# A change to a kernel

A Trainium2 kernel in raw Bass. Each change is traced through the code before it is run; then its result is given, and at the end why.

## The inputs

From the reference program:

~~~python
D_MODEL = 1024
BATCH = 1
SEQ = 256
DEPTH = 2
DEC_BATCH = 8
DEC_SEQ = 4
PAST_LEN = 1024
PAGE_SIZE = 128
N_EVEN = (DEPTH + 1) // 2
N_ODD = DEPTH // 2
EPS = 1e-6
D_A = D_MODEL // 2
CONV_A_WIDTH = 31
GDN_HEADS = 4
GDN_DK = 128
GDN_DV = 128
GDN_CONV = 4
GDN_CHUNK = 64
QKV_W = GDN_HEADS * (2 * GDN_DK + GDN_DV)
IN_AB = 2 * D_A + QKV_W + GDN_HEADS * GDN_DV + 2 * GDN_HEADS
C_PATTERNS = ((128, 1), (512, 4), (2048, 16))
N_GROUPS = len(C_PATTERNS)
C_HEADS = 8
C_HD = D_MODEL // C_HEADS
ROT_DIM = C_HD // 4
ROPE_THETA = 500000.0
ATT_BLOCK = 128
IN_C = 3 * N_GROUPS * C_HEADS * C_HD
PEER_HEADS = 8
N_KEYS = 128
N_EXPERTS = N_KEYS * N_KEYS
PEER_TOPK = 16
PEER_DKEY = 128
PEER_HALF = PEER_DKEY // 2
PEER_BLOCK = 128
PLE_DIM = 256
kernel_name = 'hybrid_conv_delta_dilated_peer_decode_step'
~~~

The reference program's inputs, by name, type and shape:

~~~text
x_prompt: float32 [1, 256, 1024]
x_sample: float32 [8, 4, 1024]
state_conv_a: float32 [1, 8, 30, 512]
state_conv_qkv: float32 [1, 8, 3, 1536]
state_delta: float32 [1, 8, 4, 128, 128]
cache_kv_w128: float32 [1, 8, 128, 2, 8, 128]
cache_kv_w512: float32 [1, 8, 512, 2, 8, 128]
cache_kv_w2048: float32 [1, 8, 1024, 2, 8, 128]
p_prompt: float32 [2, 1, 256, 256]
p_sample: float32 [2, 8, 4, 256]
norm_mix: float32 [2, 1024]
norm_ffn: float32 [2, 1024]
norm_ple: float32 [2, 1024]
norm_final: float32 [1024]
w_in_ab: float32 [1, 1024, 3080]
conv_a_w: float32 [1, 31, 512]
conv_a_b: float32 [1, 512]
ln_a_g: float32 [1, 512]
ln_a_b: float32 [1, 512]
conv_qkv_w: float32 [1, 4, 1536]
a_log: float32 [1, 4]
dt_bias: float32 [1, 4]
gdn_norm_g: float32 [1, 128]
w_out_ab: float32 [1, 1024, 1024]
w_in_c: float32 [1, 1024, 9216]
w_out_c: float32 [1, 1024, 1024]
peer_wq: float32 [2, 1024, 1024]
peer_keys: float32 [2, 8, 2, 128, 64]
peer_u: float32 [2, 16384, 1024]
peer_v: float32 [2, 16384, 1024]
ple_gate: float32 [2, 1024, 1024]
ple_proj: float32 [2, 256, 1024]
~~~

## The kernel

This version passes the check below. Parts that the changes do not touch are left out, as marked.

~~~python
from contextlib import ExitStack
from itertools import chain
import numpy as np
import concourse.bass as bass
from concourse import mybir
F32 = mybir.dt.float32
U32 = mybir.dt.uint32
ALU = mybir.AluOpType
ACT = mybir.ActivationFunctionType
AX_X = mybir.AxisListType.X
D = 1024
KC = D // 128
SEQ, DEC_B, DEC_T = 256, 8, 4
# ... lines 14 to 47 left out
class Phase:
# ... lines 49 to 56 left out
    def sb(self, name, shape, dt=F32):
        return self.ctx.enter_context(self.nc.sbuf_tensor(f"{self.name}_{name}", shape, dt))
    def ps(self, name, shape):
        return self.ctx.enter_context(self.nc.psum_tensor(f"{self.name}_{name}", shape, F32))
# ... lines 61 to 112 left out
def first_norm_phase(nc, K, T, hT, ahead):
    x, xs, h, hs, ident = K["x"], K["xs"], K["h"], K["hs"], K["ident"]
    with ExitStack() as ctx:
        P = Phase(nc, ctx, "n0")
        gain, gain_s, four = P.sb("gain", [128, D]), P.sb("gain_s", [128, 256]), P.sb("four", [128, 128])
        st = P.sb("st", [128, 3, 4])
        pt = [P.ps(f"pt{t}", [128, D]) for t in range(2)] + [P.ps("pt2", [128, 512])]
        p_sum = P.ps("p_sum", [128, 512])
# ... lines 121 to 125 left out
        with nc.Block() as block:
            @block.sync
            def _(sp):
# ... lines 129 to 134 left out
                sp.dma_start(gain[:], broadcast_rows(T["norm_mix"][0:1, :], D)).then_inc(gain_in, 16)
# ... lines 136 to 143 left out
            def _(dve):
# ... lines 145 to 154 left out
                ch.step(V.tensor_scalar(st[:, 0:2, 1:2], st[:, 0:2, 0:1], 1.0 / D, EPS, ALU.mult, ALU.add))
                dve.wait_ge(sum_ready, 1)
                ch(V.tensor_scalar(st[:, 2, 1:2], p_sum[:, 0:1], 1.0 / D, EPS, ALU.mult, ALU.add))
# ... lines 158 to 182 left out
            def _(act):
                act.wait_ge(x_in[1], 16)
                nc.scalar.activation(h[:, 1, :], x[:, 1, :], ACT.Square, accum_out=st[:, 1, 0:1]).then_inc(square_done, 1)
                act.wait_ge(mean_ready, 1)
                nc.scalar.activation(st[:, :, 2:3], st[:, :, 1:2], ACT.Sqrt).then_inc(root_ready, 1)
                act.wait_ge(cols_ready, 1)
                nc.scalar.activation(hT[:, :, 0:128], pt[0][:].rearrange("q (k c) -> q k c", k=KC), ACT.Copy)
                act.wait_ge(cols_ready, 3)
                for half in range(2):
                    nc.scalar.activation(hT[:].rearrange("p (j e) n -> p e j n", e=2)[:, half, :, SEQ:],
                                         pt[2][:, half * 128:half * 128 + 128].rearrange("p (j n) -> p j n", j=4),
                                         ACT.Copy)
QC = [4, 5, 6, 7, 0, 1, 2, 3, 8, 9, 10, 11]
AB_COLUMNS = [4, 0, 5, 1, 6, 2, 7, 3] + [8 + n for n in QC] + [20, 21, 22, 23]
def conv_delta_phase(nc, K, T, wring, w_in, w_out_in, mixT, rolls, states_stored):
    x, h, hT, ident = K["x"], K["h"], K["hT"], K["ident"]
    JOBS_A = [(kind, c) for c in range(4) for kind in ("gate", "value")]
    JOBS_A += [("qkv", i) for i in range(12)] + [("out", c) for c in range(4)]
    FIRST_QKV, FIRST_OUT = 8, 20
    LEVELS = (6, 6, 2)
    UPDATE_AT = (4, 6, 6, 4)
    GATES, CROSS, CHAIN = 0, 10, 24
    level_key = lambda lev: 12 + 2 * lev
    class Lanes:
        def __init__(self, lanes):
            self.heads = [[next(lane), i, lane] for i, lane in enumerate(lanes)]
        def run(self, limit=None):
            while self.heads:
                first = min(self.heads, key=lambda e: e[:2])
                if limit is not None and first[0] >= limit:
                    return
                first[0] = next(first[2], None)
                if first[0] is None:
                    self.heads.remove(first)
    with ExitStack() as ctx:
        P = Phase(nc, ctx, "mix0")
# ... lines 219 to 232 left out
        ca = mixT[:, 0:4, :]
# ... lines 234 to 250 left out
        Lm = lambda t, lev: first_lm[:, t, lev] if lev < 2 else later_lm[:, t, lev - 2]
        windows = P.sb("windows", [128, DEC_B, DEC_T, CAW])
        R, R_s = P.sb("solved", [128, 2, 4, 2, 128]), P.sb("solved_s", [128, 2, 128])
        S0 = P.sb("S_sample", [128, DEC_B, 4, 128])
        kd, kd_s = P.sb("k_decay", [128, 2, 4, 128]), P.sb("k_decay_s", [128, 128])
        qe = P.sb("q_exp", [128, 2, 4, 128])
        qz, wz = P.sb("q_wide_s", [128, DEC_B, 4, 32]), P.sb("w_wide_s", [128, DEC_B, 4, 32])
        M = conv[:].rearrange("p c n -> p (c n)")[:, 0:1536].rearrange("p (m h n) -> p m h n", m=3, h=GH)
        S = P.sb("S", [128, 4, 4, 128])
        u_s, vs, os_ = P.sb("u_s", [128, 128]), P.sb("v_new_s", [128, 128]), P.sb("o_s", [128, 128])
        og = conv[:].rearrange("p c n -> p (c n)")[:, 1536:1536 + 4 * NTOK].rearrange("p (h n) -> p h n", h=GH)
        banks = P.ps("banks", [128, 4096])
        bank = [banks[:, i * 512:(i + 1) * 512] for i in range(8)]
        heads = [b.rearrange("q (h c) -> q h c", h=4) for b in bank]
        low = [b[:, 0:256].rearrange("q (h c) -> q h c", h=4) for b in bank]
        high = [b[:, 256:512].rearrange("q (h c) -> q h c", h=4) for b in bank]
        cross_of = [b.rearrange("q (h s c) -> q h s c", h=4, s=2) for b in bank]
        G = lambda k: cst[:, k * 128:k * 128 + 128]
        sum_to, sum_all, sum_to_s, sum_all_s = (G(k) for k in range(4))
        mask_s = [G(4), G(5)]
        C = lambda k: cst[:, 768 + k * CHUNK:832 + k * CHUNK]
        incl, mask, id64 = C(0), [C(1 + lev) for lev in range(6)], C(7)
        first_in, q_in, a_in, delta_in, state_in = (
            P.sem(n) for n in ("first_in", "q_in", "a_in", "delta_in", "state_in"))
# ... lines 275 to 283 left out
        sig_done, glu_done, gate_done, ca_ready, mean_ready, centred, spare_ready, var_ready, ln_args, ln_root, ya_ready, ya_done = (
            P.sem(n) for n in ("sig_done", "glu_done", "gate_done", "ca_ready", "mean_ready", "centred", "spare_ready",
                               "var_ready", "ln_args", "ln_root", "ya_ready", "ya_done"))
# ... lines 287 to 294 left out
        cleared, qz_done, wS_ready, vs_done, os_ready, os_copied, oT_ready, vm_done, s_update, s_added = (
            P.sem(n) for n in ("cleared", "qz_done", "wS_ready", "vs_done", "os_ready", "os_copied", "oT_ready",
                               "vm_done", "s_update", "s_added"))
# ... lines 298 to 303 left out
        acc_of = lambda j: bank[6 + j % 2][:, 0:NTOK]
        wpiece = wring[:].rearrange("p c k n -> p (c k n)").rearrange("p (s k n) -> p s k n", s=4, k=KC)
        spare = lambda c: (sig if c < 2 else sqs)[:, c % 2, :]
# ... lines 307 to 314 left out
        with nc.Block() as block:
            @block.sync
            def _(sp):
                late = list(rolls)
# ... lines 319 to 336 left out
                for s in range(4, 12):
                    sp.wait_ge(col_ready, 2 * (s - 3))
                    sp.dma_start(wpiece[:, s % 4], T["w_ab"][:, s]).then_inc(w_in[s % 4], 16)
# ... lines 340 to 347 left out
            def _(pe):
                mm = nc.tensor.matmul
                def column(j):
                    s = j // 2
                    if j % 2 == 0:
                        pe.wait_ge(w_in[s % 4], 16 * (s // 4 + 1))
# ... lines 354 to 365 left out
                def sums(i):
# ... lines 367 to 372 left out
                    mm(bank[0][0:8, 0:NTOK], win[:, 7 - m:15 - m], sqs[:, i % 2, :], start=(i == 0), stop=(i == 7)
                       ).then_inc(sum_step, 1)
                def widen(i):
# ... lines 376 to 379 left out
                    mm(bank[1 + i % 5][:, 0:NTOK], over(ident[0:8, m], 1, 128), rs[:], start=True, stop=True
                       ).then_inc(wide_ready, 1)
                def tile(t):
                    a, b, o = bank[2 * t], bank[2 * t + 1], TILES[t][0]
# ... lines 384 to 435 left out
                    yield CHAIN
                    pe.wait_ge(xx_done[t], 6)
                    pe.wait_ge(rv_done[t], 1)
                    for hd in range(GH):
                        for c in range(2):
                            r = half(c)
                            last = mm(bank[2 * t + hd // 2][r, hd % 2 * 256:hd % 2 * 256 + 256], XX[r, t, 0, hd, :],
                                      R[r, t, hd, :, :], start=True, stop=True)
                    last.then_inc(solved[t], 1)
                def samples():
                    a, b = bank[4], bank[5]
# ... lines 447 to 495 left out
                    nc.tensor.transpose(bank[6][:, 0:128], os_[:], ident[:]).then_inc(oT_ready, 1)
                    for hd in range(GH):
                        r = slice(32 * hd, 32 * hd + 32)
                        yield (23.2, CHAIN + 1.7, CHAIN + 5.5, CHAIN + 8.5)[hd]
# ... lines 500 to 504 left out
                        elif hd == 2:
                            pe.wait_ge(s_added, 2)
                        else:
                            pe.wait_ge(s_added, 3)
                            pe.wait_ge(m_done, 3)
                            pe.wait_ge(q_done, 2)
                        for hf in range(2):
                            last = mm(bank[UPDATE_AT[hd] + hf], kd_s[r, :], vm[r, hf * 4:hf * 4 + 4, :],
                                      start=True, stop=True)
                        last.then_inc(s_update, 1)
                def columns():
                    key = CROSS + 1.5
                    for j in (21, 22, 23):
                        steps = column(j)
                        yield key
                        if j == 22:
                            pe.wait_ge(tail_q_out, 1)
                        if j == 23:
                            pe.wait_ge(tail_q_out, 3)
                            pe.wait_ge(tail_a_out, 1)
                        for _ in range(KC):
                            yield key
                            next(steps)
                            key += 0.5
                        for _ in steps:
                            pass
                def branch():
                    yield 20.6
                    pe.wait_ge(gate_done, 3)
                    pe.wait_ge(ca_ready, 1)
                    for c in range(4):
                        last = mm(bank[6][:, 0:NTOK], ones[:], ca[:, c, :], start=(c == 0), stop=(c == 3))
                    last.then_inc(mean_ready, 1)
                    yield 21.6
                    pe.wait_ge(centred, 4)
                    for c in range(4):
                        pe.wait_ge(spare_ready, c + 1)
                        last = mm(bank[6][:, 0:NTOK], ones[:], spare(c), start=(c == 0), stop=(c == 3))
                    last.then_inc(var_ready, 1)
                def tails():
                    for part, key, at in ((0, 13.2, 6), (1, 16.4, 7), (2, 18.6, 7)):
                        yield key
                        if part == 0:
                            pe.wait_ge(last_q_ready, 2)
                            pe.wait_ge(gate_done, 1)
                        elif part == 1:
                            pe.wait_ge(gate_done, 2)
                        else:
                            pe.wait_ge(tail_a_out, 1)
                        for c in range(4):
                            last = nc.tensor.transpose(bank[at][0:27, c * 128:c * 128 + 128],
                                                       last_q[:, 4 * part + c, :], ident[:])
                        last.then_inc(tail_q_ready, 1)
                        if part == 1:
                            yield 17.6
                            pe.wait_ge(last_a_ready, 2)
                            pe.wait_ge(tail_q_out, 2)
                            for c in range(4):
                                last = nc.tensor.transpose(bank[7][0:62, c * 128:c * 128 + 128], last_a[:, c, :], ident[:])
                            last.then_inc(tail_a_ready, 1)
# ... lines 565 to 594 left out
                def main():
                    yield CHAIN + 1
# ... lines 597 to 602 left out
                    pe.wait_ge(s_added, 1)
# ... lines 604 to 606 left out
                    yield CHAIN + 2
# ... lines 608 to 612 left out
                    yield CHAIN + 3
# ... lines 614 to 617 left out
                    yield CHAIN + 4
# ... lines 619 to 626 left out
                    yield CHAIN + 5
# ... lines 628 to 631 left out
                    for part in range(2):
                        yield CHAIN + 6 + part
# ... lines 634 to 638 left out
                        for hd in range(GH):
                            last = mm(bank[0][0:8, cols], win[:, 7 - hd:15 - hd], sqr[:, hd, cols], start=(hd == 0),
                                      stop=(hd == GH - 1))
                        last.then_inc(osum_ready, 1)
                    yield CHAIN + 8
                    pe.wait_ge(m_done, 3)
                    carry(3, 2)
                    yield CHAIN + 9
                    pe.wait_ge(orecip_done, 1)
                    pe.wait_ge(og_done, 1)
                    for hd in range(GH):
                        last = mm(heads[1][:, hd, :], over(ident[0:8, hd], 1, 128), rs[:, 0:128], start=True, stop=True)
                    last.then_inc(owide_ready, 1)
                    yield CHAIN + 10
                    pe.wait_ge(orecip_done, 2)
                    pe.wait_ge(og_done, 2)
                    pe.wait_ge(state_out, 4)
                    for hd in range(GH):
# ... lines 657 to 662 stand in the diff
                for t, (o, p) in enumerate(TILES[0:2]):
                    for k in range(KC):
                        mm(bank[0][0:p, t * 8:t * 8 + 8], hT[:, k, o:o + p], wab[:, k, :], start=(k == 0), stop=(k == KC - 1))
                for k in range(KC):
                    for hd in range(GH):
# ... lines 668 to 674 stand in the diff
                lanes.run(CROSS)
                for j in range(6, 11):
                    whole(j)
                for j in range(11, 19):
                    whole(j)
                    sums(j - 11)
                whole(19)
                whole(20)
                for i in range(8):
                    widen(i)
                lanes.run()
            @block.scalar
            def _(act):
                ch = Chain(act, act_steps)
                A = nc.scalar.activation
                def take(i):
                    ci, acc = QC[i], acc_of(FIRST_QKV + i)
# ... lines 692 to 694 left out
                    ch.step(A(pq[:, ci, 3:], acc[:, 0:SEQ], ACT.Copy))
                    ch.settle()
                    A(sq[:, ci, :, 3:], acc[:, SEQ:].rearrange("p (b t) -> p b t", b=DEC_B), ACT.Copy
# ... lines 698 to 706 left out
                def exps(t):
# ... lines 708 to 713 left out
                    else:
                        A(eg_s[:], bank[5][:, 0:128], ACT.Exp)
# ... lines 716 to 721 left out
                def gate_out(c):
                    act.wait_ge(col_ready, FIRST_OUT + c + 1)
                    A(mixT[:, 4 + c, :], acc_of(FIRST_OUT + c), ACT.Silu).then_inc(gate_done, 1)
                def tile(t):
                    for lev in range(1, 6):
                        yield level_key(lev) + 0.5
                        act.wait_ge(p_ready[t], lev + 1)
                        A(P1[:, t], low[2 * t], ACT.Copy).then_inc(p_copied[t], 1)
                    yield CHAIN + 0.5
                    act.wait_ge(solved[t], 1)
                    A(R[:, t, 2:4], bank[2 * t + 1].rearrange("p (h s n) -> p h s n", h=2, s=2), ACT.Copy
                      ).then_inc(uw_done[t], 1)
# ... lines 734 to 740 left out
                def samples():
                    yield 23.35
                    act.wait_ge(oT_ready, 1)
                    A(sqr[:, :, SEQ:], bank[6][:, 0:128].rearrange("p (h n) -> p h n", h=GH), ACT.Square
                      ).then_inc(sqr_s_done, 1)
                def branch():
                    yield 21.2
                    for c in range(4):
                        act.wait_ge(centred, c + 1)
                        A(spare(c), ca[:, c, :], ACT.Square).then_inc(spare_ready, 1)
                    yield 22.2
                    act.wait_ge(ln_args, 1)
                    A(mean, mean, ACT.Sqrt).then_inc(ln_root, 1)
                    yield CHAIN + 2.7
                    act.wait_ge(ya_ready, 1)
                    for c in range(4):
                        A(ca[:, c, :], ca[:, c, :], ACT.Silu, scale=wa[:, c, 32:33], bias=wa[:, c, 33:34]).then_inc(ya_done, 1)
                    yield CHAIN + 4.7
                    A(gt[0:8, 0, 0:1], scale8[:], ACT.Sqrt)
                def tails():
                    yield 12.95
                    A(last_a[:, :, 0:30], pa[:, :, SEQ:SEQ + 30], ACT.Copy).then_inc(last_a_ready, 1)
                    A(last_a[:, :, 30:62].rearrange("p c (b t) -> p c b t", b=DEC_B),
                      sa[:, :, :, 30:34], ACT.Copy).then_inc(last_a_ready, 1)
                    for part, key, at in ((0, 13.7, 6), (1, 16.7, 7), (2, 19.1, 7)):
                        yield key
                        act.wait_ge(tail_q_ready, part + 1)
                        A(tail_q[:, part * 512:part * 512 + 512], bank[at][0:27, :], ACT.Copy).then_inc(tail_q_out, 1)
                        if part == 1:
                            yield 18.1
                            act.wait_ge(tail_a_ready, 1)
                            A(tail_a, bank[7][0:62, :], ACT.Copy).then_inc(tail_a_out, 1)
                def main():
                    for n, at in ((0, 0), (1, 2), (2, 0)):
                        yield CHAIN + 1.5 + n
                        act.wait_ge(state_ready, n + 1)
                        A(S[:, n], heads[at], ACT.Copy).then_inc(state_out, 1)
                    for part, at in ((0, 1), (1, 3)):
                        yield CHAIN + 4.5 + part
                        act.wait_ge(o_ready, part + 1)
                        A(sqr[:, :, part * 128:part * 128 + 128].rearrange("p h (c n) -> p c h n", c=2),
                          bank[at].rearrange("p (c h n) -> p c h n", c=2, h=GH), ACT.Square).then_inc(sqr_done, 1)
                    for part in range(2):
                        yield CHAIN + 7 + part
                        act.wait_ge(oargs_done, part + 1)
                        A(rs[:, PART[part]], rs[:, PART[part]], ACT.Sqrt).then_inc(oroot_done, 1)
                    yield CHAIN + 9
                    act.wait_ge(state_ready, 4)
                    A(S[:, 3], heads[2], ACT.Copy).then_inc(state_out, 1)
# ... lines 790 to 810 left out
                Lanes([tile(0), tile(1), main(), gates(), samples(), branch(), tails()]).run()
                act.wait_ge(ya_done, 4)
            @block.gpsimd
            def _(pool):
# ... lines 815 to 857 left out
                pool.dma_start(wring[:, 0], T["w_out0"][:, 0]).then_inc(w_out_in[0], 16)
                pool.wait_ge(col_ready, 24)
                pool.dma_start(wring[:, 1], T["w_out0"][:, 1]).then_inc(w_out_in[1], 16)
# ... lines 861 to 866 left out
                for h in range(GH):
                    pool.wait_ge(s_added, h + 1)
                    pool.dma_start(T["out_delta_s"][0][:, h].rearrange("b k v -> k b v"), S0[:, :, h, :]
                                   ).then_inc(states_stored, 16)
                pool.wait_ge(state_out, 4)
                pool.dma_start(T["out_delta_p"][0, 0].rearrange("h k v -> k h v"), S[:, 3]).then_inc(states_stored, 16)
            @block.vector
            def _(dve):
# ... lines 875 to 896 left out
                def glu(c):
                    dve.wait_ge(col_ready, 2 * c + 2)
                    dve.wait_ge(sig_done, c + 1)
                    acc, s = acc_of(2 * c + 1), sig[:, c % 2, :]
                    ch.step(TT(pa[:, c, 30:], acc[:, 0:SEQ], s[:, 0:SEQ], ALU.mult))
                    ch.step(TT(sa[:, c, :, 30:], acc[:, SEQ:].rearrange("p (b t) -> p b t", b=DEC_B),
# ... lines 903 to 934 left out
                def normalize(i):
                    dve.wait_ge(wide_ready, i + 1)
                    dve.wait_ge(silu_done, i + 1)
                    TT(conv[:, QC[i], :], conv[:, QC[i], :], bank[1 + i % 5][:, 0:NTOK], ALU.mult).then_inc(norm_done, 1)
                def tile(t):
                    o = TILES[t][0]
                    a, b = bank[2 * t], heads[2 * t + 1]
# ... lines 942 to 988 left out
                    yield CHAIN + 0.5
                    dve.wait_ge(solved[t], 1)
                    V.tensor_copy(R[:, t, 0:2], a.rearrange("p (h s n) -> p h s n", h=2, s=2)).then_inc(uw_done[t], 1)
                def samples():
                    a, b = bank[4], bank[5]
# ... lines 994 to 1044 left out
                    for h in range(GH):
                        if h == 1:
                            yield CHAIN + 0.9
# ... lines 1048 to 1052 left out
                            STT(out=og[:, :, SEQ:], in0=bank[6][:, 0:128].rearrange("p (h n) -> p h n", h=GH), scalar=gn[:, 0:1],
                                in1=mixT[:, 4:8, SEQ:], op0=ALU.mult, op1=ALU.mult).then_inc(og_s_done, 1)
                        yield (23.7, CHAIN + 4, CHAIN + 6.7, CHAIN + 11.7)[h]
# ... lines 1056 to 1060 left out
                        last.then_inc(s_added, 1)
                def branch():
                    key = level_key(0) + 0.6
                    yield key
                    for _ in convolve(11):
                        yield key
                    step = (20.3 - key) / len(taps)
                    while taps:
                        key += step
                        yield key
                        tap()
                    yield 20.4
                    ch.settle()
                    dve.wait_ge(samples_done, 4)
                    dve.sem_inc(ca_ready, 1)
                    yield 20.9
                    dve.wait_ge(mean_ready, 1)
                    for c in range(4):
                        STT(out=ca[:, c, :], in0=bank[6][:, 0:NTOK], scalar=-1.0 / D_A, in1=ca[:, c, :],
                            op0=ALU.mult, op1=ALU.add).then_inc(centred, 1)
                    yield 21.9
                    dve.wait_ge(var_ready, 1)
                    TS(mean, bank[6][:, 0:NTOK], 1.0 / D_A, EPS, ALU.mult, ALU.add).then_inc(ln_args, 1)
                    yield 22.55
                    dve.wait_ge(ln_root, 1)
                    ch(V.reciprocal(mean, mean))
                    yield CHAIN + 3.6
                    dve.wait_ge(centred, 4)
                    for c in range(4):
                        ch.step(TT(ca[:, c, :], ca[:, c, :], mean, ALU.mult))
                    ch.settle()
                    dve.sem_inc(ya_ready, 1)
# ... lines 1093 to 1099 left out
                def main():
                    yield CHAIN + 1
# ... lines 1102 to 1108 left out
                    yield CHAIN + 2.5
# ... lines 1110 to 1116 left out
                    yield CHAIN + 3.5
                    dve.wait_ge(q_ready, 2)
                    TT(qe[:, 1, :, half(0)], qe[:, 1, :, half(0)], low[4], ALU.subtract).then_inc(q_done, 1)
                    for part, at in ((0, 1), (1, 3)):
                        yield CHAIN + 4.6 + part
# ... lines 1122 to 1124 left out
                        for c in range(2):
                            cols = slice(part * 128 + c * CHUNK, part * 128 + (c + 1) * CHUNK)
                            last = STT(out=og[:, :, cols], in0=(low, high)[c][at], scalar=gn[:, 0:1],
                                       in1=mixT[:, 4:8, cols], op0=ALU.mult, op1=ALU.mult)
# ... lines 1129 to 1132 left out
                    for part in range(2):
                        yield CHAIN + 6.5 + part
                        dve.wait_ge(osum_ready, part + 1)
                        TS(rs[:, PART[part]], bank[0][0:8, PART[part]], 1.0 / GD, EPS, ALU.mult, ALU.add).then_inc(oargs_done, 1)
                    for part in range(2):
                        yield CHAIN + (7.4, 8.9)[part]
                        dve.wait_ge(oroot_done, part + 1)
                        V.reciprocal(rs[:, PART[part]], rs[:, PART[part]]).then_inc(orecip_done, 1)
                    for part in range(2):
                        yield CHAIN + 10.5 + part
                        dve.wait_ge(owide_ready, part + 1)
                        dve.wait_ge(og_done, part + 1)
                        if part:
                            dve.wait_ge(og_s_done, 1)
                            wide = banks[:, 0:2048].rearrange("p (a n) -> p a n", a=2)[:, :, 0:320].rearrange(
                                "p a (h n) -> p a h n", h=2)
                            pair = lambda ap: ap.rearrange("p (a h) n -> p a h n", a=2)
                            ch.step(TT(pair(mixT[:, 4:8, PART[1]]), pair(og[:, :, PART[1]]), wide, ALU.mult))
                        else:
                            ch.step(TT(mixT[:, 4:8, PART[0]], og[:, :, PART[0]], heads[1], ALU.mult))
# ... lines 1153 to 1158 left out
                for t in range(2):
                    ch.step(V.tensor_copy(ab[:, t, :], bank[0][:, t * 8:t * 8 + 8]))
                ch.step(V.tensor_copy(ab[:, 2, :].rearrange("p (a h) -> p a h", h=4)[:, :, 0], bank[0][:, 16:18]))
# ... lines 1162 to 1175 left out
                lanes = Lanes([tile(0), tile(1), samples(), main(), branch()])
                lanes.run(CROSS)
# ... lines 1178 to 1182 left out
                TS(rs[:], bank[0][0:8, 0:NTOK], 1.0, EPS, ALU.mult, ALU.add).then_inc(eps_done, 1)
# ... lines 1184 to 1192 left out
                lanes.run()
RING = 10
PAIR = 2 * TOPK
DIAGS = 4
PAIRS = [(g, hp) for g in (0, 1) for hp in range(PH // 2)] + [(2, 0)]
N_SLOTS = len(PAIRS) * PAIR
FIRST = (0, 4 * PAIR, 8 * PAIR)
LAST = (4 * PAIR - 1, 8 * PAIR - 1, N_SLOTS - 1)
QUERY_AT = {1: 4, 3: 5, 5: 6, 7: 7, **{12 + 8 * i: 8 + i for i in range(PH)}}
NORMS = [("ffn", 0), ("ffn", 2), ("ffn", 1), ("ple", 0), ("next", 0), ("ple", 1), ("next", 1), ("ple", 2), ("next", 2)]
def rest(n):
    for _ in range(n):
        yield
def tail_phase(nc, K, T, layer, wring, following, w_out_there=None, copies=(), states_stored=None):
    x, xs, h, hs, hT, mixT, ident = (K[n] for n in ("x", "xs", "h", "hs", "hT", "mixT", "ident"))
    last_layer = layer == DEPTH - 1
    table = T[f"peer_uv{layer}"]
    group_of = lambda n: PAIRS[n // PAIR][0]
    at = {which: i for i, which in enumerate(NORMS)}
    turned = [which for which in NORMS if which[0] != "next" or not last_layer]
    turn_at = {which: i for i, which in enumerate(turned)}
    with ExitStack() as ctx:
        P = Phase(nc, ctx, f"tail{layer}")
        four, iota = P.sb("four", [128, 128]), P.sb("iota", [128, 16])
        qT, keysT = P.sb("qT", [128, PH, NTOK]), P.sb("keysT", [128, PH, NKEY])
# ... lines 1218 to 1228 left out
        st = P.sb("stats", [128, len(NORMS), 4])
        gain_a, gain_b, gain_s = P.sb("gain_a", [128, D]), P.sb("gain_b", [128, D]), P.sb("gain_s", [128, 3, 256])
        w_big = P.sb("w_big", [128, 2 * KC * 512])
        pT, sg = P.sb("pT", [128, 2, NTOK]), P.sb("gate_ple", [128, 2, 512])
        ring = P.sb("ring", [128, RING - 4, 2 * D])
        flat = wring[:].rearrange("p c k n -> p (c k n)")
        home = {6: 2, 7: 3, 8: 0, 9: 1}
        slot = lambda r: flat[:, home[r] * 2 * D:(home[r] + 1) * 2 * D] if r in home else ring[:, r, :]
# ... lines 1237 to 1244 stand in the diff
        landed = [P.sem(f"landed{r}") for r in range(RING)]
        gain_in, gain_s_in, four_in, next_in, const_in, ple_in, w_emb_in, hs_in, stored = (
            P.sem(n) for n in ("gain_in", "gain_s_in", "four_in", "next_in", "const_in", "ple_in", "w_emb_in", "hs_in", "stored"))
        added, part_ready, sum_ready, mean_ready, root_ready, rows_ready, cols_ready, hT_ready = (
            P.sem(n) for n in ("added", "part_ready", "sum_ready", "mean_ready", "root_ready", "rows_ready",
                               "cols_ready", "hT_ready"))
        o_ready, q_ready, q_copied, score_ready, exp_ready, dot_ready, diag_ready, slot_done = (
            P.sem(n) for n in ("o_ready", "q_ready", "q_copied", "score_ready", "exp_ready", "dot_ready",
# ... lines 1253 to 1256 left out
        first_score = lambda i, c: (ps if i else acc[1])[:, c * 512:c * 512 + NKEY]
        queries = [(n, 0, 128) for n in range(PH)] + [(n, 128, NTOK) for n in range(PH)]
        gate_at = {(0, 0): 0, (0, 1): 1, (1, 0): 2, (1, 1): 3, (2, 0): 4}
        def gate_psum(g, c):
            if g == 2:
                return sp2[:, 0:256], acc[0][:, 512:768]
            return (sp2[:, 0:512], sp2[:, 512:1024]) if c == 0 else (acc[g][:, 0:512], acc[g][:, 512:1024])
        mark, exp_after = {}, {}
        with nc.Block() as block:
            @block.vector
            def _(dve):
# ... lines 1268 to 1279 left out
                def mean(kind, g):
# ... lines 1281 to 1284 left out
                    else:
                        dve.wait_ge(sum_ready, 1 + ("ffn", "ple", "next").index(kind))
                        src = ps[:, 0:1]
                    V.tensor_scalar(st[:, q, 1:2], src, 1.0 / D, EPS, ALU.mult, ALU.add).then_inc(mean_ready, 1)
# ... lines 1289 to 1306 left out
                def add_out(g, c):
                    if g < 2:
                        cols = slice(c * 512, (c + 1) * 512)
                        dve.wait_ge(o_ready, 1 + 3 * g + c)
                        ch.step(V.tensor_tensor(x[:, g, cols], x[:, g, cols], acc[g][:, cols], ALU.add))
                    else:
                        dve.wait_ge(o_ready, 3)
                        ch.step(V.tensor_tensor(xs[:], xs[:], sp2[:, 0:256], ALU.add))
                def add_experts(g):
                    dve.wait_ge(slot_done, LAST[g] + 1)
                    if g < 2:
                        ch.step(V.tensor_tensor(x[:, g, :], x[:, g, :], acc[g][:], ALU.add))
                    else:
                        ch.step(V.tensor_tensor(xs[:], xs[:], acc[0][:, 0:256], ALU.add))
# ... lines 1321 to 1328 left out
                def search(j):
                    s = lambda m: ps[:, score_at(m)]
# ... lines 1331 to 1471 left out
                def dot_product(n):
# ... lines 1473 to 1476 left out
                    u = slot(r)[:, 0:D]
# ... lines 1478 to 1546 left out
            def _(act):
# ... lines 1548 to 1553 left out
                def copy_columns(kind, g):
                    act.wait_ge(cols_ready, turn_at[kind, g] + 1)
                    if g < 2:
                        src = (acc[g] if kind == "ffn" else sp2)[:].rearrange("q (k c) -> q k c", k=KC)
                        A(hT[:, :, g * 128:g * 128 + 128], src, ACT.Copy).then_inc(hT_ready, 1)
                    else:
                        src = sp2[:, 512:768].rearrange("p (e j n) -> p e j n", e=2, j=4)
# ... lines 1561 to 1563 left out
                def copy_query(i):
                    n, lo, hi = queries[i]
                    act.wait_ge(q_ready, i + 1)
                    A(qT[:, n, lo:hi], sp2[:, i % 2 * 512:i % 2 * 512 + hi - lo], ACT.Copy).then_inc(q_copied, 1)
# ... lines 1568 to 1645 left out
            def _(pe):
                mm = nc.tensor.matmul
                def project_out(g, c):
                    if g == 2:
                        for k in range(KC):
                            for j in range(4):
                                last = mm(sp2[32 * j:32 * j + 32, 0:256], mixT[:, k, SEQ:NTOK],
                                          wring[:, j // 2, k, j % 2 * 256:j % 2 * 256 + 256],
                                          start=(k == 0), stop=(k == KC - 1))
# ... lines 1655 to 1661 stand in the diff
                def spread_sum(kind):
                    pe.wait_ge(part_ready, 1 + ("ffn", "ple", "next").index(kind))
                    mm(ps[:, 0:1], four[:], st[:, at[kind, 2], 0:1], start=True, stop=True).then_inc(sum_ready, 1)
                def turn(kind, g):
                    pe.wait_ge(rows_ready, at[kind, g] + 1)
                    if kind == "ffn":
                        dst = acc[g] if g < 2 else sp2
                        if g == 2:
                            pe.wait_ge(q_copied, 2)
                    else:
                        dst = sp2
# ... lines 1673 to 1685 left out
                def query(i):
# ... lines 1687 to 1691 left out
                    for k in range(KC):
                        last = mm(sp2[:, i % 2 * 512:i % 2 * 512 + hi - lo], w_query[:, n, k, :], hT[:, k, lo:hi],
# ... lines 1694 to 1705 left out
                def scores(j):
# ... lines 1707 to 1710 left out
                    for m in range(4):
                        r = slice(m % 2 * 64, m % 2 * 64 + 64)
                        for quad in range(1 if g < 2 else 4):
                            head = (hp if g < 2 else quad) * 2 + m // 2
                            q = slice(0, 128) if g < 2 else slice(quad * 32, quad * 32 + 32)
                            last = mm(ps[q, score_at(m)], qT[r, head, o:o + p], keysT[r, head, :],
                                      start=True, stop=True)
                    last.then_inc(score_ready, 1)
                def weighted_sum(n):
                    g = group_of(n)
                    v = slot(n % RING)[:, D:2 * D]
# ... lines 1722 to 1727 left out
                    if g < 2:
                        for c in range(2):
                            last = mm(acc[g][:, c * 512:(c + 1) * 512], diag[:, n % DIAGS, :],
                                      v[:, c * 512:(c + 1) * 512], start=first, stop=final)
                    else:
                        for j in range(4):
                            last = mm(acc[0][32 * j:32 * j + 32, 0:256], diag[:, n % DIAGS, 0:32],
# ... lines 1735 to 1813 left out
            def _(sp):
                if not w_out_there:
                    for c in range(2):
                        sp.dma_start(wring[:, c], T[f"w_out{layer}"][:, c]).then_inc(w_out_in[c], 16)
                sp.dma_start(gain_a[:], broadcast_rows(T["norm_ffn"][layer:layer + 1, :], D)).then_inc(gain_in, 16)
                sp.dma_start(w_query[:, 0:2], T[f"w_query{layer}"][:, 0:2]).then_inc(w_query_in[0], 16)
                sp.dma_start(four[:], T["c_four"]).then_inc(four_in, 16)
                sp.dma_start(gain_s[:], T["gain_s"][3 * layer + 1:3 * layer + 4].rearrange("a p n -> p a n")
                             ).then_inc(gain_s_in, 16)
                sp.dma_start(keysT[:], T[f"keysT{layer}"]).then_inc(const_in, 16)
                sp.dma_start(iota[:], T["c_iota"]).then_inc(const_in, 16)
                for c in range(1, 4):
                    sp.dma_start(w_query[:, 2 * c:2 * c + 2], T[f"w_query{layer}"][:, 2 * c:2 * c + 2]
                                 ).then_inc(w_query_in[c], 16)
                sp.dma_start(gain_b[:], broadcast_rows(T["norm_ple"][layer:layer + 1, :], D)).then_inc(ple_in, 16)
                sp.dma_start(pT[:], T[f"pT{layer}"]).then_inc(ple_in, 16)
                for to, frm, done in copies:
                    sp.dma_start(to, frm).then_inc(done, 16)
                sp.wait_ge(o_ready, 5)
                sp.dma_start(w_emb, T[f"w_emb{layer}"][:, 0]).then_inc(w_emb_in, 16)
# ... lines 1834 to 1840 left out
                sp.dma_start(gain_a[:], broadcast_rows(next_gain, D)).then_inc(next_in, 16)
                sp.wait_ge(q_ready, len(queries))
                for c in range(2):
                    sp.dma_start(w_gate[:, c], T[f"w_gate{layer}"][:, c]).then_inc(w_gate_in[c], 16)
# ... lines 1845 to 1853 left out
                for c, (to, frm, there) in enumerate(following):
# ... lines 1855 to 1858 left out
            def _(pool):
                if states_stored is not None:
                    pool.wait_ge(states_stored, 16 * (GH + 1))
# ... lines 1862 to 1883 left out
LATE = 6
HEAD = (4, 0)
# ... lines 1886 to 1889 left out
def dilated_phase(nc, K, T, wring, w_in, mixT, w_out_in, late_out):
    hT, h, ident = K["hT"], K["h"], K["ident"]
# ... lines 1892 to 1901 left out
    with ExitStack() as ctx:
        P = Phase(nc, ctx, "mix1")
# ... lines 1904 to 1917 left out
        acc = P.ps("acc", [128, 1024])
        turned, scores_p, units_p, wide = (P.ps("turned", [128, 512]), P.ps("scores_p", [128, 1024]),
                                           P.ps("units_p", [128, 512]), P.ps("wide", [128, 1024]))
# ... lines 1921 to 1933 left out
        acc_of = lambda n: acc[:, n % 2 * 512:n % 2 * 512 + 512]
        u_of = lambda half, n: 8 * half + n
        parts = lambda half, n: sum(1 + UNITS[i % 8][1] for i in range(u_of(half, n)))
        def scores_of(half, n):
            return acc if half and n % 2 else scores_p
# ... lines 1939 to 1950 left out
        with nc.Block() as block:
            @block.tensor
            def _(pe):
                mm = nc.tensor.matmul
                def job(n, side):
                    c, t = JOBS[n]
                    o, p = TILES[t]
                    w = wring[:, c % 2]
                    if t == 0:
                        pe.wait_ge(w_in[c % 2], 16 * (c // 2 + 1))
# ... lines 1961 to 2260 left out
            def _(act):
# ... lines 2262 to 2322 left out
                def sample_close(half):
# ... lines 2324 to 2329 left out
                    A(mixT[:, half * HH:half * HH + HH, SEQ:NTOK].rearrange("p j (b t) -> p b j t", b=DEC_B),
# ... lines 2331 to 2345 left out
                def take_out(half, n):
# ... lines 2347 to 2349 left out
                    A(mixT[:, half * HH + j, it * 128:it * 128 + 128], out_of(half, n), ACT.Copy).then_inc(out_done, 1)
# ... lines 2351 to 2407 left out
            def _(sp):
# ... lines 2409 to 2443 left out
                def copies(n):
# ... lines 2445 to 2447 left out
                copies(len(late) - sum(BESIDE.values()))
                for c in range(18):
# ... lines 2450 to 2452 left out
                    if c < 16:
                        sp.dma_start(wring[:, c % 2], T["w_qkv"][:, c + 2]).then_inc(w_in[c % 2], 16)
                    else:
                        sp.dma_start(wring[:, c % 2], T["w_out1"][:, c % 2]).then_inc(w_out_in[c % 2], 16)
                    if c == 17:
                        store(3 * c + 2)
                    copies(BESIDE.get(c, 0))
# ... lines 2460 to 2477 left out
OUTS = [("y_p", (1, SEQ, D)), ("y_s", (DEC_B, DEC_T, D)), ("conv_a_p", (1, 1, 30, D_A)),
# ... lines 2479 to 2483 left out
def build(nc, T):
    with ExitStack() as ctx:
        P = Phase(nc, ctx, "all", clears=False)
        K = {"x": P.sb("x", [128, 2, D]), "xs": P.sb("xs", [128, 256]), "ident": P.sb("ident", [128, 128]),
             "h": P.sb("h", [128, 3, D]), "hs": P.sb("hs", [128, 256]), "hT": P.sb("hT", [128, KC, NTOK]),
             "mixT": P.sb("mixT", [128, KC, NTOK])}
        x, xs, h, hT, mixT = K["x"], K["xs"], K["h"], K["hT"], K["mixT"]
        cache_out, late_out = P.sem("cache_out"), P.sem("late_out")
        rolls = [(to, frm, cache_out) for gi, samples, rows in ((1, range(DEC_B), 256), (2, range(DEC_B - LATE), 256),
                                                                (0, range(DEC_B), 128))
                 for to, frm in roll_pieces(T, gi, samples, rows)]
        rolls += [(to, frm, cache_out) for to, frm in late_pieces(T)[:EARLY]]
        with ExitStack() as c2:
            P1 = Phase(nc, c2, "mid")
            wring = P1.sb("wring", [128, 2, KC, 512])
            with ExitStack() as c3:
                P0 = Phase(nc, c3, "l0")
                states_stored = P1.sem("states_stored")
                w_ab_in, w_out_in = [P0.sem(f"w_ab_in{i}") for i in range(4)], [P1.sem(f"w_out0_in{i}") for i in range(2)]
                wpiece = wring[:].rearrange("p c k n -> p (c k n)").rearrange("p (s k n) -> p s k n", s=4, k=KC)
                first_norm_phase(nc, K, T, hT, [(wpiece[:, s], T["w_ab"][:, s], w_ab_in[s]) for s in range(4)])
                conv_delta_phase(nc, K, T, wring, w_ab_in, w_out_in, mixT, rolls[:24] + rolls[24 + HEAD[0]:],
                                 states_stored)
            w_in, w_out1_in = [P1.sem(f"w_in{i}") for i in range(2)], [P1.sem(f"w_out1_in{i}") for i in range(2)]
            tail_phase(nc, K, T, 0, wring, [(wring[:, c], T["w_qkv"][:, c], w_in[c]) for c in range(2)], w_out_in,
                       rolls[24:24 + HEAD[0]], states_stored)
            dilated_phase(nc, K, T, wring, w_in, mixT, w_out1_in, late_out)
            tail_phase(nc, K, T, 1, wring, (), w_out1_in)
        with nc.Block() as block:
            @block.sync
            def _(sp):
                sp.wait_ge(cache_out, 16 * len(rolls))
                sp.wait_ge(late_out, 16 * len(late_pieces(T)[EARLY:]))
def roll_pieces(T, gi, samples, rows):
    src, dst = T[f"cache_kv_w{PATTERNS[gi][0]}"][0], T[f"out_kv{gi}_s"][0]
    keep = dst.shape[1] - DEC_T
    drop = src.shape[1] - keep
    flat = lambda ap: ap.rearrange("r k h e -> r (k h e)")
    return [(flat(dst[b, r:min(r + rows, keep)]), flat(src[b, drop + r:drop + min(r + rows, keep)]))
            for b in samples for r in range(0, keep, rows)]
def roll_cache(eng, T, gi, cache_out, samples=range(DEC_B)):
# ... lines 2525 to 2527 left out
    for b in samples:
# ... lines 2529 to 2533 left out
def kernel(**inputs):
# ... lines 2535 to 2547 left out
    arrays["w_ab"] = by_rows(w[:, 0:IN_AB - 8].reshape(D, 24, 128)[:, AB_COLUMNS].reshape(D, IN_AB - 8), 256)
# ... lines 2549 to 2569 left out
    for layer in range(DEPTH):
        arrays[f"w_out{layer}"] = by_rows(np.asarray(inputs["w_out_c" if layer else "w_out_ab"][0]), 512)
        arrays[f"w_gate{layer}"] = by_rows(np.asarray(inputs["ple_gate"][layer]), 512)
        arrays[f"w_query{layer}"] = by_rows(np.asarray(inputs["peer_wq"][layer]), 128)
        arrays[f"w_emb{layer}"] = by_rows(np.asarray(inputs["ple_proj"][layer]), D)
        arrays[f"keysT{layer}"] = np.ascontiguousarray(
            np.asarray(inputs["peer_keys"][layer]).transpose(1, 3, 0, 2).reshape(128, PH, NKEY))
        p = np.concatenate([np.asarray(inputs["p_prompt"][layer, 0]), np.asarray(inputs["p_sample"][layer]).reshape(NS, PLE)])
        arrays[f"pT{layer}"] = np.ascontiguousarray(p.T.reshape(2, 128, NTOK).transpose(1, 0, 2))
        arrays[f"peer_uv{layer}"] = np.concatenate([inputs["peer_u"][layer], inputs["peer_v"][layer]], axis=1)
    arrays.update({f"c_{k}": v for k, v in shape_constants().items()})
    T = {k: nc.dram_tensor(f"in_{k}", a.shape, mybir.dt.from_np(a.dtype), kind="ExternalInput").ap()
         for k, a in arrays.items()}
# ... lines 2583 to 2587 left out
~~~

## The check

Each version is built for the chip and then run in the instruction-level simulator with its race detector on. The run must end, and the outputs must be finite and agree with the reference within bounds. A version can fail by a data race, a semaphore race, a deadlock, NaN or inf, wrong values, a read of memory that it has not written, or a refusal by the build. The simulator fills memory that was never written with NaN and refuses most reads of bytes that still belong to an earlier tile. The race detector takes semaphore waits and drains, with what follows from them, as order. Queue order serves between TensorE's matmuls and transposes, except in the row-tile case below; on another engine it does not order a compute instruction's write after an earlier compute instruction's read, whatever the distance. It also counts as data races, when nothing orders them, two engines on one PSUM bank and 32-partition quadrant, reads included; two matmuls from different row tiles of one tiling mode into one bank and quadrant; and two Pool instructions in which different Q7 cores both read or both write the same 16 partitions, the cores being counted from each operand's start partition. A wait on an engine's compute instruction covers its earlier compute instructions. Most reads of SBUF or PSUM bytes last written under another tensor's name are refused, padding included.

## Change 1, to the kernel above

~~~diff
--- before.py
+++ after.py
@@ -657,6 +657,14 @@
                         dst = bank[hd // 2 * 2][:, hd % 2 * 160:hd % 2 * 160 + 160]
                         last = mm(dst, over(ident[0:8, hd], 1, 128), rs[:, 128:NTOK], start=True, stop=True)
                     last.then_inc(owide_ready, 1)
+                def begin_projection():
+                    yield CHAIN + 12
+                    pe.wait_ge(ya_done, 4)
+                    pe.wait_ge(s_added, 3)
+                    for c in range(2):
+                        pe.wait_ge(w_out_in[c], 16)
+                        for k in range(KC // 2):
+                            mm(bank[6 + c], mixT[:, k, 0:128], wring[:, c, k, :], start=(k == 0), stop=False)
                 whole(0)
                 whole(1)
                 pe.wait_ge(first_in, 32)
@@ -668,7 +676,7 @@
                         last = mm(bank[0][32 * hd:32 * hd + 32, 16:18], hT[:, k, SEQ:],
                                   wab[:, k, :].rearrange("p (a h) -> p h a", h=GH)[:, hd, :], start=(k == 0), stop=(k == KC - 1))
                 last.then_inc(ab_ready, 1)
-                lanes = Lanes([tile(0), tile(1), samples(), main(), branch(), tails(), columns()])
+                lanes = Lanes([tile(0), tile(1), samples(), main(), branch(), tails(), columns(), begin_projection()])
                 for j in range(2, 6):
                     whole(j)
                 pe.wait_ge(delta_in, 16 * 5)
@@ -1237,8 +1245,9 @@
         w_query = w_big[:].rearrange("p (h k n) -> p h k n", h=PH, k=KC)
         w_gate = w_big[:].rearrange("p (c k n) -> p c k n", c=2, k=KC)
         w_emb = mixT[:].rearrange("p k n -> p (k n)")[:, 0:2 * D].rearrange("p (k n) -> p k n", k=2)
-        acc = [P.ps(f"acc{b}", [128, D]) for b in range(2)]
-        ps, sp2 = P.ps("scores_p", [128, D]), P.ps("spare", [128, D])
+        sp2, ps = P.ps("spare", [128, D]), P.ps("scores_p", [128, D])
+        acc = [P.ps(f"acc{b}", [128, D]) for b in (1, 0)][::-1]
+        begun = 0 if layer else KC // 2
         w_out_in = w_out_there or [P.sem(f"w_out_in{c}") for c in range(2)]
         w_query_in = [P.sem(f"w_query_in{c}") for c in range(4)]
         w_gate_in = [P.sem(f"w_gate_in{c}") for c in range(2)]
@@ -1655,7 +1664,7 @@
                     else:
                         if g == 0:
                             pe.wait_ge(w_out_in[c], 16)
-                        for k in range(KC):
+                        for k in range(begun if g == 0 else 0, KC):
                             last = mm(acc[g][:, c * 512:(c + 1) * 512], mixT[:, k, g * 128:g * 128 + 128],
                                       wring[:, c, k, :], start=(k == 0), stop=(k == KC - 1))
                     last.then_inc(o_ready, 1)
~~~

### Trace

1. The diff, hunk by hunk.
- Hunk 1 adds the TensorE lane `begin_projection` in `conv_delta_phase`. At key `CHAIN + 12` = 36 it waits on `ya_done` ≥ 4, `s_added` ≥ 3 and `w_out_in[c]` ≥ 16. It then issues 2 × 4 matmuls that write `bank[6]` and `bank[7]` of `mix0_banks` and read `mixT[:, 0:4, 0:128]` and `wring[:, c, k, :]`, with `start=(k == 0)` and `stop=False`.
- Hunk 2 adds that lane to the TensorE `Lanes` list.
- Hunk 3 reorders the PSUM allocations of `tail_phase` to `spare`, `scores_p`, `acc1`, `acc0`, and defines `begun` (4 in layer 0, 0 in layer 1).
- Hunk 4 makes `project_out` for `g == 0` run `k` from `begun` to 7.

2. Do the two halves of the sum meet at one address? `banks` is `[128, 4096]` fp32, 16 KiB per partition, so all 8 banks, and `bank[i]` is physical bank i. In the tail each `[128, D]` tensor is 4 KiB, two banks. The comprehension runs `b` = 1 and then 0, and `[::-1]` gives `acc[0]` = `acc0`, allocated last. With ascending allocation: `spare` in banks 0-1, `scores_p` 2-3, `acc1` 4-5, `acc0` 6-7. Then `acc[0][:, c * 512:(c + 1) * 512]` is bank 6 + c, the same bytes as `bank[6 + c]`. The total stays at four tensors, 8 banks. The allocator is not printed; the ascending order is what the change relies on.

3. Operands of the new matmuls. The stationary operand `mixT[:, k, 0:128]` is `[128, 128]` in SBUF, the moving operand `wring[:, c, k, :]` is `[128, 512]` in SBUF, and the output is `[128, 512]` fp32, one full bank. The shapes equal those of `project_out`. All three are legal for TensorE.

4. Is `mixT[:, 0:4]` final when read? `ca = mixT[:, 0:4, :]`. Its last printed write is `A(ca[:, c, :], ca[:, c, :], ACT.Silu, ...).then_inc(ya_done, 1)` for c = 0..3, so `ya_done` ends at 4. `pe.wait_ge(ya_done, 4)` is the full count from one engine. The later VectorE writes go to `mixT[:, 4:8, ...]`, which k = 0..3 do not read. Closed by that wait.

5. Is `wring` holding `w_out0`? Pool issues `dma_start(wring[:, 0], ...).then_inc(w_out_in[0], 16)` and the same for `wring[:, 1]`. Each semaphore has one DMA in this phase, and the wait is for the full 16. The second DMA follows `pool.wait_ge(col_ready, 24)`, which column 23 supplies from key 11.5 onward, well before key 36. Pool issues both before its `s_added` waits. No cycle appears in the printed lines; Pool lines 815 to 857 are left out.

6. Are the earlier readers of banks 6 and 7 done? `UPDATE_AT = (4, 6, 6, 4)` and `bank[UPDATE_AT[hd] + hf]` give: hd 0 banks 4-5, hd 1 banks 6-7, hd 2 banks 6-7, hd 3 banks 4-5. VectorE raises `s_added` once per h: 1, 2, 3, 4. `s_added` ≥ 3 therefore covers the add for h = 2, the last use of banks 6-7 by the update, and every earlier VectorE instruction, among them the `og` read of `bank[6]` at `CHAIN + 0.9` and the reads at keys 20.9 and 21.9. The add for h = 3 at key 35.7 belongs to banks 4-5 by the table; its lines are left out. The `wide` view reads columns 0:320 and 1024:1344, banks 0 and 2. No VectorE overlap remains.

7. ScalarE readers of banks 6-7: `tail_q` and `tail_a` copies at keys 13.7 to 19.1, the `Square` of `bank[6]` at key 23.35, and `gate_out`, whose keys are left out. The `ya_done` activations stand at key 26.7, after the first two groups, so the wait covers them. TensorE already waited on `gate_done` ≥ 3 at key 20.6 and reused bank 7 for the state updates afterwards. This suspicion ends with no race found.

8. Can the lane hang? Key 36 is above every printed TensorE key (the last is `CHAIN + 10`), so the lane is issued last. `s_added` ≥ 3 was already waited for at hd = 3, key 32.5. `ya_done` depends on `ya_ready`, raised by VectorE after key 27.6 from `ln_root`, none of which needs the new lane. All waits are met.

9. The written-bits between the halves. The Trainium skill, "PSUM — Partial Sum Buffer", states that a `first_mm` matmul clears the bits of its bank on the quadrants it writes, that a matmul without the flag adds where the bit is set, that the bits belong to physical PSUM and are shared by aliasing tensors, and that `last_mm` has no effect. Trip c = 0, k = 0 clears bank 6 and overwrites; k = 1..3 add. Trip c = 1 does the same in bank 7. All 128 partitions and 512 columns end with bits set. In the tail, k = 4..7 all have `start=False` and `stop` at k = 7. The sample projection writes `sp2`, banks 0-1, and `g = 1` writes banks 4-5. `turn("ffn", 0)` writes `acc[0]` only after `rows_ready`, which follows the add. On the chip the arithmetic would give the whole sum over k = 0..7; the order of the tail calls is left out.

10. Who wrote the bytes of `acc0` under that name before the first read? In layer 0 the first access to `tail0_acc0` is `mm(acc[g][:, c * 512:(c + 1) * 512], ..., start=(k == 0), ...)` with k = 4, so `start=False`. By step 9 the bits are set, so this matmul adds onto the bank's contents: it consumes the old values. Those bytes were last written through `bank[6 + c]`, a view of `mix0_banks`, whose `ExitStack` closed at the end of `conv_delta_phase`. No instruction writes them as `tail0_acc0` first. The check refuses most reads of bytes last written under another tensor's name, and most reads of bytes that still belong to an earlier tile. The accumulate at c = 0, k = 4 is such a read. This happens on every schedule.

11. The other reading of step 2. If the allocator did not place `acc0` on banks 6-7, the same matmul would still add onto, or overwrite, bytes of `mix0_banks`, and half of the sum would be missing from `x[:, 0]`. The refusal stands wherever the bits are set.

12. Remaining places. The group in `mix0_banks` is left with `stop=False` and is never read under that name; whether the builder objects to an open group or to a tensor first touched with `start=False`, the Trainium skill does not say. The new matmuls carry no increment; the later overwrites of `wring` and `mixT` wait for `o_ready`, raised by later TensorE matmuls, which covers them. Layer 1 has `begun` = 0 and differs only in bank placement; `ps`, `sp2` and each `acc` keep separate bank pairs.

13. Weighing. Steps 3 to 8 close the races and waits of the new lane by printed lines. Step 10 finds a fault that is certain if the simulator counts the accumulation as a read: the first tail matmul adds onto bytes still owned by `mix0_banks`. A pass needs the simulator to treat the accumulate purely physically, in which case step 9 gives right values. The forecast is a refused read at `project_out(0, 0)`, k = 4, in layer 0.

Verdict before the run: it reads memory that it has not written, or goes out of bounds (chance of passing: 33 in 100).

### Result

The version read memory that it had not written, or went out of bounds.

~~~text
RuntimeError: Attempt to read data for psum tensor tail0_acc0 (id: 9) accessed memory that's potentially conflicting with
  - mix0_banks (line 60, 
~~~

## Trying a fix

Step 10 found it: `tail0_acc0` in the message is the destination of the layer 0 accumulate at c = 0, k = 4, and `mix0_banks`, created through line 60, owns the half sum. The message is cut after that line number. A repair must keep one PSUM tensor across both phases.

~~~diff
--- before.py
+++ after.py
@@ -195,5 +195,5 @@
 QC = [4, 5, 6, 7, 0, 1, 2, 3, 8, 9, 10, 11]
 AB_COLUMNS = [4, 0, 5, 1, 6, 2, 7, 3] + [8 + n for n in QC] + [20, 21, 22, 23]
-def conv_delta_phase(nc, K, T, wring, w_in, w_out_in, mixT, rolls, states_stored):
+def conv_delta_phase(nc, K, T, wring, w_in, w_out_in, mixT, rolls, states_stored, banks):
     x, h, hT, ident = K["x"], K["h"], K["hT"], K["ident"]
     JOBS_A = [(kind, c) for c in range(4) for kind in ("gate", "value")]
@@ -260,5 +260,4 @@
         u_s, vs, os_ = P.sb("u_s", [128, 128]), P.sb("v_new_s", [128, 128]), P.sb("o_s", [128, 128])
         og = conv[:].rearrange("p c n -> p (c n)")[:, 1536:1536 + 4 * NTOK].rearrange("p (h n) -> p h n", h=GH)
-        banks = P.ps("banks", [128, 4096])
         bank = [banks[:, i * 512:(i + 1) * 512] for i in range(8)]
         heads = [b.rearrange("q (h c) -> q h c", h=4) for b in bank]
@@ -1212,5 +1211,5 @@
     for _ in range(n):
         yield
-def tail_phase(nc, K, T, layer, wring, following, w_out_there=None, copies=(), states_stored=None):
+def tail_phase(nc, K, T, layer, wring, following, w_out_there=None, copies=(), states_stored=None, banks=None):
     x, xs, h, hs, hT, mixT, ident = (K[n] for n in ("x", "xs", "h", "hs", "hT", "mixT", "ident"))
     last_layer = layer == DEPTH - 1
@@ -1246,6 +1245,7 @@
         w_gate = w_big[:].rearrange("p (c k n) -> p c k n", c=2, k=KC)
         w_emb = mixT[:].rearrange("p k n -> p (k n)")[:, 0:2 * D].rearrange("p (k n) -> p k n", k=2)
-        sp2, ps = P.ps("spare", [128, D]), P.ps("scores_p", [128, D])
-        acc = [P.ps(f"acc{b}", [128, D]) for b in (1, 0)][::-1]
+        banks = P.ps("banks", [128, 4 * D]) if banks is None else banks
+        sp2, ps = banks[:, 0:D], banks[:, D:2 * D]
+        acc = [banks[:, 3 * D:4 * D], banks[:, 2 * D:3 * D]]
         begun = 0 if layer else KC // 2
         w_out_in = w_out_there or [P.sem(f"w_out_in{c}") for c in range(2)]
@@ -2512,9 +2512,12 @@
                 wpiece = wring[:].rearrange("p c k n -> p (c k n)").rearrange("p (s k n) -> p s k n", s=4, k=KC)
                 first_norm_phase(nc, K, T, hT, [(wpiece[:, s], T["w_ab"][:, s], w_ab_in[s]) for s in range(4)])
+                shared = c2.enter_context(ExitStack())
+                banks = shared.enter_context(nc.psum_tensor("mid_banks", [128, 4096], F32))
                 conv_delta_phase(nc, K, T, wring, w_ab_in, w_out_in, mixT, rolls[:24] + rolls[24 + HEAD[0]:],
-                                 states_stored)
+                                 states_stored, banks)
             w_in, w_out1_in = [P1.sem(f"w_in{i}") for i in range(2)], [P1.sem(f"w_out1_in{i}") for i in range(2)]
             tail_phase(nc, K, T, 0, wring, [(wring[:, c], T["w_qkv"][:, c], w_in[c]) for c in range(2)], w_out_in,
-                       rolls[24:24 + HEAD[0]], states_stored)
+                       rolls[24:24 + HEAD[0]], states_stored, banks)
+            shared.close()
             dilated_phase(nc, K, T, wring, w_in, mixT, w_out1_in, late_out)
             tail_phase(nc, K, T, 1, wring, (), w_out1_in)
~~~

Both halves now address columns 3072 to 4095 of one live tensor, so k = 4 adds to bytes of its own name. PSUM stays at 4096 columns: the tensor opens after the first norm and closes before `dilated_phase`. The tail's four names become views, which printed uses accept. Left-out uses that need a tensor handle, or a race on banks 6 and 7 that the refusal hid, are the remaining risks; a pass is more likely. Chance of passing: 77 in 100.

The patched version passed the check.

The pass confirms that the half sum can stay open across both phases when `banks` is one live tensor, and that no left-out use refused the views; it was not run on a chip. The patch cures the fault: the halves meet by column, not by placement. If the allocator did place the four tail tensors in ascending order, the matmuls write the same banks as before the patch; what the patch adds is that one live tensor owns the bytes and fixes where the halves meet. Its "must" holds only while the sum stays open in PSUM. The change is kept whole; layer 1's merged tensor is not proven needed.

## Why change 1 failed

The deciding rule is the check's: most reads of bytes last written under another tensor's name are refused. Before the change the matmul of `project_out` at k = 0 had `start=True` and overwrote, so no old byte was read.

The Trainium skill, "PSUM — Partial Sum Buffer", says the written-bits belong to physical PSUM and aliasing tensors share them, so a chip would likely sum correctly provided `acc0` lands on banks 6 and 7; the allocator is not printed (not run).

The trace in hindsight. Step 10 decided it. Step 5 has one false number: key 11.5 is where the `columns` lane starts, with column 21; column 23 runs at keys 19.5 to 23, still before key 36, so the step's conclusion stands. The result settles step 12's doubt, since the build accepted the group left with `stop=False` and the tensor first touched with `start=False`. It confirms the refusal that step 13 made conditional, though not which instruction read. Step 2's ascending placement was a guess and stays open, because `mix0_banks` covers every bank and any placement conflicts; the patched version no longer needs it. Step 7's list of ScalarE readers is incomplete: `take` also reads banks 6 and 7 through `acc_of`. Its `gate_done` ≥ 3 does not cover the fourth `gate_out` either, which reads bank 7; the patched run showed no race there. Steps 5, 6, 7 and 9 rested partly on left-out lines; the patched version keeps the lane's waits unchanged, which supports them in the simulator only.

To carry over. When a change starts a PSUM accumulation in one phase and finishes it with `start=False` in another, check that both halves write one tensor that stays allocated across both; reordering allocations so that addresses coincide leaves the bytes under the old name.
